# A change to a kernel

A Trainium2 kernel in raw Bass. Each change is traced through the code before it is run; then its result is given, and at the end why.

## The inputs

From the reference program:

~~~python
D_MODEL = 1024
BATCH = 1
SEQ = 256
DEPTH = 2
DEC_BATCH = 8
DEC_SEQ = 4
PAST_LEN = 2048
PAGE_SIZE = 128
N_EVEN = (DEPTH + 1) // 2
N_ODD = DEPTH // 2
CONV_W = 4
EPS = 1e-6
D_RNN = D_MODEL
LRU_BLOCKS = 8
LRU_BW = D_RNN // LRU_BLOCKS
LRU_C = 8.0
D_INNER = 2 * D_MODEL
SSD_HEADDIM = 64
SSD_HEADS = D_INNER // SSD_HEADDIM
SSD_GROUPS = 4
SSD_HPG = SSD_HEADS // SSD_GROUPS
SSD_STATE = 128
SSD_CONV_DIM = D_INNER + 2 * SSD_GROUPS * SSD_STATE
SSD_IN_DIM = D_INNER + SSD_CONV_DIM + SSD_HEADS
SSD_CHUNK = 128
N_MEM = 256
MEM_HEADS = 4
MEM_HD = D_MODEL // MEM_HEADS
D_FF = 2816
N_EXPERTS = 8
TOP_K = 2
D_FF_EXPERT = 3584
kernel_name = 'hybrid_rglru_ssd_memxattn_decode_step'
~~~

The reference program's inputs, by name, type and shape:

~~~text
x_prompt: float32 [1, 256, 1024]
x_sample: float32 [8, 4, 1024]
state_lru_h: float32 [1, 8, 1024]
state_lru_conv: float32 [1, 8, 3, 1024]
state_ssd: float32 [1, 8, 32, 64, 128]
state_ssd_conv: float32 [1, 8, 3, 3072]
cache_mem_k: float32 [2, 8, 256, 4, 256]
cache_mem_v: float32 [2, 8, 256, 4, 256]
mem_prompt: float32 [1, 256, 1024]
norm_mix: float32 [2, 1024]
norm_mem: float32 [2, 1024]
norm_memkv: float32 [2, 1024]
norm_ffn: float32 [2, 1024]
norm_final: float32 [1024]
lru_w_in: float32 [1, 1024, 2048]
lru_conv_w: float32 [1, 4, 1024]
lru_conv_b: float32 [1, 1024]
lru_w_a: float32 [1, 8, 128, 128]
lru_b_a: float32 [1, 1024]
lru_w_x: float32 [1, 8, 128, 128]
lru_b_x: float32 [1, 1024]
lru_lam: float32 [1, 1024]
lru_w_out: float32 [1, 1024, 1024]
ssd_w_in: float32 [1, 1024, 5152]
ssd_conv_w: float32 [1, 4, 3072]
ssd_conv_b: float32 [1, 3072]
ssd_dt_bias: float32 [1, 32]
ssd_a_log: float32 [1, 32]
ssd_d: float32 [1, 32]
ssd_norm_g: float32 [1, 2048]
ssd_w_out: float32 [1, 2048, 1024]
mem_w_q: float32 [2, 1024, 1024]
mem_w_k: float32 [2, 1024, 1024]
mem_w_v: float32 [2, 1024, 1024]
mem_w_o: float32 [2, 1024, 1024]
ffn_w1: float32 [1, 1024, 2816]
ffn_w3: float32 [1, 1024, 2816]
ffn_w2: float32 [1, 2816, 1024]
moe_router: float32 [1, 1024, 8]
moe_w1: float32 [1, 8, 1024, 3584]
moe_w3: float32 [1, 8, 1024, 3584]
moe_w2: float32 [1, 8, 3584, 1024]
~~~

## The kernel

This version passes the check below. Parts that the changes do not touch are left out, as marked.

~~~python
from contextlib import ExitStack
import concourse.bass as bass
from concourse import mybir
F32 = mybir.dt.float32
F32R = mybir.dt.float32r
I32 = mybir.dt.int32
ALU = mybir.AluOpType
ACT = mybir.ActivationFunctionType
AX = mybir.AxisListType
P = 128
D = 1024
KD = D // P
# ... lines 13 to 25 left out
MH = 4
NMEM = 256
FF = 2816
KF = FF // P
NE = 8
ROWS_BLOCKS = 3 * NE + 3
FIRST_BLOCK = (1, NE + 2)
FE = 3584
KFE = FE // P
FB = FE // 512
EPS = 1e-6
NEVER = -2.0 ** 60
CH = 1024
RAW = 7
HL = 7
CPE = 3 * KFE
# ... lines 42 to 48 stand in the diff
                  ("ident", 128), ("tri", 128), ("tri_s", 32), ("last", 128), ("last_s", 32),
                  ("is_last", 8), ("in_seq", 8), ("ones", 128), ("before", 128),
                  ("lower", 64), ("ebase", 8), ("eps", 1), ("first", 128), ("iota", 128)]:
# ... lines 52 to 57 stand in the diff
GATES = [4, 1, 1, 2, 2, 2, 1, 1, 2]
assert sum(GATES) == KI
SOON, SOON_AT = 3, 10
HOMES = 4
def plan():
    def memory(l):
        q = [(("k", l, j), "dve", 1) for j in range(KD)]
        for nb in range(2):
            q += [(("v", l, nb, 0), "act", 3), (("v", l, nb, 1), "act", 1)]
# ... lines 67 to 73 stand in the diff
        p += [(("r", j), "act", int(j == 0)), (("i", j), "act", int(j == 0))]
        if j in KEYS_AFTER:
            p += memory(1)[KEYS_AFTER[j]:KEYS_AFTER[j] + 1]
    p += memory(1)[EARLY:]
    p += [(("lru out", j), "dve", 1) for j in range(KD)]
    def attention(l):
        q = second([(("q", l, j), "dve", 1) for j in range(KD)], ("norm", 3 * l + 1))
        q += [(("scores", l, h), "act", 0) for h in range(MH)]
        for b in range(NB):
            if b == NB // 2:
                q += [(("probs", l, i), "dve", 0) for i in range(4)]
            q += [(("s scores", l, b), "act" if b == NB - 1 else None, 2)]
        q += [(("o", l, j), "dve", 0) for j in range(KD)]
        q += [(("s probs", l), "act", 0)]
        q += [(("s o", l, b), "act" if b == NB - 1 else None, 2) for b in range(NB)]
        return q + [(("s o turn", l), "dve", 0)] + [(("mem out", l, j), "dve", 1) for j in range(KD)]
# ... lines 90 to 93 left out
    p += second(up, ("norm", 2))
    p += [(("f2", j), "dve", -(-KF * (j + 1) // 8) + KF * j // -8) for j in range(KD)]
    p += [(("norm", 3), "act", 0)] + [(("xbc", c), "act", 1) for c in range(3)] + [("dt t", "act", 0), ("dt", "dve", 0)]
# ... lines 97 to 128 left out
    p += [("norm t", "act", 0), ("logits", "dve", 0)]
# ... lines 130 to 143 left out
    at, free = [], {}
# ... lines 145 to 165 left out
NRING = len(RING)
# ... lines 167 to 169 left out
def build_program(nc, t):
    NEED = []
# ... lines 172 to 186 left out
    with ExitStack() as ctx:
        def sem(name):
            return ctx.enter_context(nc.semaphore(name))
        base = -(-nc.sbuf_base // 64) * 64
        arena = nc.alloc_sbuf_tensor("arena", [P, (nc.sbuf_usable_end - base) // 4 - 64], F32)
        def at(name, shape, dtype, offset):
            return nc.alloc_sbuf_tensor_at(name, [P] + shape, dtype, offset=offset, align_bytes=4)
# ... lines 194 to 200 left out
        S = [area + i * SLOT for i in range(11)]
# ... lines 202 to 208 left out
        small = at("small", [NSMALL], F32, o_small)
        def par(name):
            a, n = SMALL[name]
            return small[:, a:a + n]
        ident, tri, ones = par("ident"), par("tri"), par("ones")
        eps = par("eps")
        h = at("h", [KD, NT], F32, S[0])
        h_hi = at("h_hi", [KD, NT], F32R, S[1])
        h_lo = at("h_lo", [KD, NT], F32R, S[2])
        rt = at("rt", [NT], F32, tail)
        small_t = at("small_t", [NT], F32, tail)
        rs = at("rs", [NT], F32, tail + NT * 4)
        nc8 = at("nc8", [KD], F32, tail + 2 * NT * 4)
        sp = at("sp", [6, 96], F32, tail + 2 * NT * 4 + 64)
        dt_off = tail + 2 * NT * 4 + 64 + 6 * 96 * 4
        dt = at("dt", [3, HEADS], F32, dt_off)
        adt = at("adt", [3, HEADS], F32, dt_off + 384)
        acs = at("acs", [3 * HEADS], F32, dt_off + 2240)
        nacs = at("nacs", [2, HEADS], F32, dt_off + 768)
        dec = at("dec", [2, HEADS], F32, dt_off + 2240 + 384)
# ... lines 229 to 235 stand in the diff
        kmem = [at(f"kmem{l}", [KD, NMEM], F32, (S[9], S[1])[l]) for l in range(2)]
        vmem = [at(f"vmem{l}", [2, D], F32, S[8]) for l in range(2)]
        rmt = at("rmt", [NMEM + 2], F32, dt_off + 1472)
        rm = at("rm", [NMEM + 2], F32, dt_off + 2560)
        assert dt_off + 2560 + (NMEM + 2) * 4 <= end
        gate = at("gate", [KD, NT], F32, S[3])
        conv = at("conv", [KD, PADW], F32, S[9])
        conv_t = at("conv_t", [2, PADW], F32, S[0])
        xc = at("xc", [KD, NT], F32, S[5])
        xc_hi = at("xc_hi", [KD, NT], F32R, S[6])
        xc_lo = at("xc_lo", [KD, NT], F32R, S[7])
        rg = at("rg", [KD, NT], F32, S[8])
        ig = at("ig", [KD, NT], F32, S[2])
        decay = at("decay", [KD, NT], F32, S[0])
        expm = at("expm", [KD, NT], F32, S[9])
# ... lines 251 to 257 left out
        kt = at("kt", [KD, NMEM], F32, S[4])
        vt = at("vt", [2, D], F32, S[5])
        pr = at("pr", [8, NMEM], F32, S[6])
        prs = at("prs", [NMEM], F32, S[3])
# ... lines 262 to 266 left out
        so = at("so", [NMEM], F32, S[3] + 4096)
# ... lines 268 to 342 left out
        row = at("row", [3, NE], F32, o_r + 2144)
        far = at("far", [2, 3, NE], F32, o_r + 2240)
        msk = at("msk", [3, NE], F32, o_r + 2432)
        own_row = at("own_row", [2, 3], F32, o_r + 2528)
        row_i = at("row_i", [2, 3], I32, o_r + 2592)
        g12 = at("g12", [2, 3], F32, o_r + 2656)
        ss = at("ss", [3], F32, o_r + 2720)
        rms = at("rms", [3], F32, o_r + 2752)
        inv = at("inv", [3], F32, o_r + 2784)
        rms_tok = at("rms_tok", [3], F32, o_r + 2816)
        rs_tok = at("rs_tok", [3], F32, o_r + 2848)
        sel0 = at("sel0", [3, P], F32, o_g)
        cmax = at("cmax", [1], F32, o_r + 3008)
        cmax_i = at("cmax_i", [1], I32, o_r + 3072)
        assert o_r + 3104 <= tail
        ps = ctx.enter_context(nc.psum_tensor("ps", [P, 8, 512], F32))
# ... lines 359 to 364 stand in the diff
        kv_out = sem("kv_out")
        k1_out = sem("k1_out")
        kv_in = sem("kv_in")
        out_done = sem("out_done")
        x_out = sem("x_out")
        hi_done = sem("hi_done")
        lo_done = sem("lo_done")
        full = sem("full")
        act_freed = sem("act_freed")
        dve_freed = sem("dve_freed")
        chain = sem("chain")
        sq_done = sem("sq_done")
        h_done = sem("h_done")
        hh_done = sem("hh_done")
        hl_done = sem("hl_done")
# ... lines 380 to 477 left out
        REST_USES = 16 * sum(place == ("split", 0) for place in PLACE)
        X_BANK = [0, 1, 2, 3, 4, 7]
        VIRTUAL = [(0, NE), (NE, 2 * NE)]
# ... lines 481 to 514 left out
                cap = min(cap, ORDER[NEED[g]])
            if key[0] == "s o turn":
                cap = min(cap, ORDER[NEED[g]] + 1)
            AHEAD.append(min(ORDER[NEED[g]] + HL - 1, cap))
            assert AHEAD[g] >= ORDER[NEED[g]]
        def landing(i):
            kind, n = PLACE[i]
            if kind == "ring":
                return landed[n % RAW], 16 * (n // RAW + 1)
            s = n if kind == "split" else RAW + n
            same = (("split", s), ("soon", s - RAW), ("home", s - RAW))
            return rest_landed[s], 16 * (1 + sum(PLACE[k] in same for k in range(i)))
        def landing_place(i):
            kind, n = PLACE[i]
            if kind == "soon":
                return soon[:, SOON - 1 - n, :]
# ... lines 531 to 536 stand in the diff
            return buf.rearrange("p (b x) -> p b x", x=n * 32 + TS)[:, :, 0:n * 32] \
                .rearrange("p b (j s) -> p b j s", s=32)[:, :, :, 0:TS]
        def by_sequence(ap3):
            return ap3.rearrange("p j (b t) -> p b j t", t=TS)
        def samples(ap2, width, first, n):
            return ap2.rearrange("p (b w) -> p b w", w=width)[:, :, first:first + n]
        def overflow(eng):
            eng.wait_ge(cnt_done, 1)
# ... lines 545 to 552 stand in the diff
                    sp.wait_ge(y_done, KD)
                else:
                    sp.wait_ge(y_done, KD + GROUPS)
                    sp.wait_ge(full, KEY["state", 1, GROUPS - 1] + 1)
                first = NEED[KEY["s scores", l, 0]] - 2
                for k in range(first, first + HOMES):
                    sp.dma_start(landing_place(k), t["stream"][k, :, :]).then_inc(landing(k)[0], 16)
            for i in range(NSTAT):
                kind, n = PLACE[i]
                if TAKER[i] == KEY["xbc", SOON_AT]:
                    sp.wait_ge(full, KEY["f2", KD - 1] + 1)
                    for k in STATE_CHUNK[:SOON]:
                        sp.dma_start(landing_place(k), t["stream"][k, :, :]).then_inc(landing(k)[0], 16)
                for l in range(2):
                    if TAKER[i] == KEY["q", l, 3]:
                        keys_home(l)
                if kind in ("soon", "home"):
                    continue
                if kind == "split":
                    sp.wait_ge(full, CHUNK_GROUP[CHUNK_OF[SPLIT_BEFORE[i]]] + 1)
                elif n >= RAW:
                    before = RING[n - RAW]
                    if HALVED[before]:
                        sp.wait_ge(lo_done, ORDER[before] + 1)
                    else:
                        sp.wait_ge(full, TAKER[before] + 1)
# ... lines 579 to 585 stand in the diff
                with sp.Fori(0, VIRTUAL[c][1] // NE) as turn:
                    with sp.Fori(0, NE) as e:
                        for p in range(CPE):
                            src = t["experts"][bass.ds(e * CPE + p, 1), :, :].rearrange("a p n -> p (a n)")
                            sp.wait_ge(s.lo, turn * (NE * CPE) + e * CPE + p + 1)
                            sp.dma_start(raw[:, (NRING + p) % RAW, :], src) \
                                .then_inc(s.landed[(NRING + p) % RAW], 16)
            sp.wait_ge(lo_done, NSPLIT)
            experts(0)
            over = overflow(sp)
            with sp.If(over > P):
                experts(1)
                sp.nop()
            sp.nop()
        @block.scalar
        def _(act):
            ptr = [0]
            def hi_upto(n):
                while ptr[0] < min(n, NSPLIT):
                    o = ptr[0]
                    k = CHUNK_OF[o]
                    act.wait_ge(*landing(k))
                    if o >= HL:
                        act.wait_ge(full, max(CHUNK_GROUP[CHUNK_OF[o - HL]], AS_IS_BEFORE.get(o, 0)) + 1)
                    act.activation(w_hi[:, o % HL, :], landing_place(k), ACT.Copy).then_inc(hi_done, 1)
                    ptr[0] += 1
            def ready(key, n=512, rows=P):
                g = KEY[key]
                hi_upto(AHEAD[g])
                act.wait_ge(full, g + 1)
                return bank(g, n, rows)
            def squares_and_hi(wait_tile, src, sq, hi, gain, first=0, last=KD):
                for j in range(first, last):
                    wait_tile(j)
                    act.activation(sq[:, j, :], src[:, j, :], ACT.Square).then_inc(sq_done, 1)
                    if gain is not None:
                        act.activation(hi[:, j, :], src[:, j, :], ACT.Identity, scale=gain[:, j:j + 1]) \
                            .then_inc(hh_done, 1)
            def residual(key, gain):
                def wait_tile(j):
                    hi_upto(AHEAD[KEY[key + (j,)]])
                    act.wait_ge(dve_freed, FREED[KEY[key + (j,)]][1])
                squares_and_hi(wait_tile, x, h, h_hi, gain)
            def root(key, buf, n):
                b = ready(key, n)
                act.activation(buf[:, 0:n], b, ACT.Sqrt, bias=eps[:, 0:1], scale=1.0 / D).then_inc(act_freed, 1)
            def few(key, cols):
                b = ready(key + " t", NT, cols)
                act.activation(small_t[0:cols, :], b, ACT.Copy).then_inc(act_freed, 1)
            def values(l):
                for nb in range(2):
                    for m in range(2):
                        b = ready(("v", l, nb, m))
                        act.activation(vmem[l][:, m, nb * 512:(nb + 1) * 512], b, ACT.Identity,
                                       scale=rm[:, NMEM + m:NMEM + m + 1]).then_inc(act_freed, 1)
                act.wait_ge(act_freed, FREED[KEY["v", l, 1, 1]][1])
# ... lines 642 to 663 stand in the diff
            act.wait_ge(dve_freed, FREED[KEY["k", 0, KD - 1]][1])
            act.dma_start(t["out_k"][0], kmem[0][:, :, :]).then_inc(kv_out, 16)
            act.wait_ge(rs_done, 1)
            values(0)
            act.wait_ge(sp_abs, 1)
            act.activation(sp[:, 1, 0:KD], sp[:, 0, 0:KD], ACT.Exp, scale=-1.0).then_inc(sp_exp, 1)
            act.wait_ge(sp_sum, 1)
            act.activation(sp[:, 3, 0:KD], sp[:, 2, 0:KD], ACT.Ln).then_inc(sp_ln, 1)
            root(("norm", 0), rt, NT)
            for j in range(KD):
                hi_upto(AHEAD[KEY["gate", j]])
                act.wait_ge(dve_freed, FREED[KEY["gate", j]][1])
                act.activation(gate[:, j, :], gate[:, j, :], ACT.Gelu_apprx_tanh).then_inc(gelu_done, 1)
            def first_tap(j):
                hi_upto(AHEAD[KEY["xb", j]])
# ... lines 679 to 681 left out
                act.activation(conv_t[:, j % 2, 0:PADW - CW + 1], conv[:, j, 0:PADW - CW + 1], ACT.Identity,
                               scale=par("lru_cw")[:, 4 * j:4 * j + 1], bias=par("lru_cb")[:, j:j + 1]) \
                    .then_inc(tap_done, 1)
            first_tap(0)
            def sigmoids(first, last):
                for j in range(first, last):
# ... lines 688 to 691 left out
            for j in range(KD):
                if j + 1 < KD:
                    first_tap(j + 1)
                hi_upto(AHEAD[KEY["xb", min(j + 2, KD - 1)]])
# ... lines 696 to 702 left out
            for j in range(KD):
                hi_upto(ORDER[NEED[KEY["k", 1, EARLY]]] + 3 + j)
                for k in (2 * (j % 4), 2 * (j % 4) + 1):
                    if j < 4:
                        act.activation(decay[:, k, :], rg[:, k, :], ACT.Exp, scale=nc8[:, k:k + 1]) \
                            .then_inc(a_done, 1)
                        act.wait_ge(xi_done, k + 1)
                        act.activation(tanh[:, k, :], rg[:, k, :], ACT.Tanh, scale=nc8[:, k:k + 1]) \
                            .then_inc(e2_done, 1)
                    else:
                        act.wait_ge(q_done, k + 1)
                        act.activation(expm[:, k, :], expm[:, k, :], ACT.Sqrt, scale=-1.0).then_inc(root_done, 1)
            hi_upto(ORDER[NEED[KEY["v", 1, 0, 0]] - 3] + HL)
            act.wait_ge(dve_freed, FREED[KEY["k", 1, KD - 1]][1])
            act.dma_start(t["out_k"][1], kmem[1][:, :, :]).then_inc(k1_out, 16)
            for j in range(KD):
                act.wait_ge(y_done, j + 1)
                if j == KD // 2:
                    hi_upto(ORDER[NEED[KEY["v", 1, 0, 0]] - 3] + HL + 1)
# ... lines 722 to 724 left out
            residual(("lru out",), gains("g_mem", 0))
            def attention(l):
                root(("norm", 3 * l + 1), rt, NT)
                hi_upto(AHEAD[KEY["q", l, KD - 1]])
# ... lines 729 to 732 left out
                for hd in range(MH):
                    b = ready(("scores", l, hd))
                    act.wait_ge(max_done, 5 * l + hd + 1)
                    for tt in range(2):
                        k = 2 * hd + tt
                        a = act.activation(pr[:, k, :], b[:, tt * NMEM:(tt + 1) * NMEM], ACT.Exp,
                                           bias=nmx[:, k:k + 1], scale=1.0 / 16, accum_out=rsum[:, k:k + 1])
                    a.then_inc(act_freed, 1)
                b = ready(("s scores", l, NB - 1), NMEM)
                act.wait_ge(max_done, 5 * l + 5)
                act.activation(prs[:, :], b, ACT.Exp, bias=nmx[:, 8:9], scale=1.0 / 16, accum_out=rsum[:, 8:9]) \
# ... lines 744 to 747 left out
                b = ready(("s probs", l), NMEM)
# ... lines 749 to 755 left out
                b = ready(("s o", l, NB - 1), NMEM)
                act.activation(so[:, :], b, ACT.Copy).then_inc(act_freed, 1)
                b = ready(("s o turn", l), NMEM)
# ... lines 759 to 761 left out
            residual(("mem out", 0), gains("g_ffn", 0))
            root(("norm", 2), rt, NT)
# ... lines 764 to 766 left out
            for f in range(KF):
                hi_upto(AHEAD[KEY["f1", f]])
# ... lines 769 to 773 left out
                hi_upto(AHEAD[KEY["f3", f]])
# ... lines 775 to 777 left out
            root(("norm", 3), rt, NT)
            for j in range(KD):
                act.wait_ge(h_done, j + 1)
                act.activation(h_hi[:, j, :], h[:, j, :], ACT.Copy).then_inc(hh_done, 1)
            def step_sizes():
                few("dt", HEADS)
                hi_upto(AHEAD[KEY["dt"]])
                act.wait_ge(sp_abs, 2)
                act.activation(sp[:, 1, :], sp[:, 0, :], ACT.Exp, scale=-1.0).then_inc(sp_exp, 1)
                act.activation(last_dec[:, :], par("a_log"), ACT.Exp).then_inc(alog_exp, 1)
                act.wait_ge(sp_sum, 2)
                act.activation(sp[:, 3, :], sp[:, 2, :], ACT.Ln).then_inc(sp_ln, 1)
# ... lines 790 to 793 left out
            for c in range(NXBC):
# ... lines 795 to 803 left out
                act.activation(cv_t[:, c % 2, 0:PADW - CW + 1], cv[:, c % 3, 0:PADW - CW + 1], ACT.Identity,
                               scale=par("ssd_cw")[:, 4 * c:4 * c + 1], bias=par("ssd_cb")[:, c:c + 1]) \
# ... lines 806 to 834 left out
            def send(b):
                hi_upto(AHEAD[KEY["s state", b, GROUPS - 1]])
# ... lines 837 to 877 left out
            act.activation(grt[:, :], b, ACT.Sqrt, bias=eps[:, 0:1], scale=GROUPS / DI).then_inc(act_freed, 1)
# ... lines 879 to 882 left out
            residual(("ssd out",), gains("g_mem", 1))
            attention(1)
            residual(("mem out", 1), None)
            b = ready("norm t", 3)
            act.activation(rms_tok[:, 0:2], b[:, 0:2], ACT.Sqrt, bias=eps[:, 0:1], scale=1.0 / D)
            act.activation(rms_tok[0:32, 2:3], b[0:32, 2:3], ACT.Sqrt, bias=eps[0:32, 0:1], scale=1.0 / D) \
                .then_inc(act_freed, 1)
            act.wait_ge(rs_done, 7)
            for i in range(6):
                rows = TOK[i // 2][1]
                b = ready(("ht", i), rows=rows)
                act.activation(htok[0:rows, i // 2, (i % 2) * 512:(i % 2 + 1) * 512], b, ACT.Identity,
                               scale=rs_tok[0:rows, i // 2:i // 2 + 1]).then_inc(act_freed, 1)
# ... lines 896 to 898 left out
            def experts(c):
                s = PASSES[c]
                def hi(e, p):
                    slot = (NRING + p) % RAW
                    first = 16 * ((NRING + p) // RAW) if c == 0 else REST_USES + 16 * (p // RAW)
                    act.wait_ge(s.landed[slot], e * (16 * CPE // RAW) + first + 16)
# ... lines 905 to 951 left out
            for m, (c0, n) in enumerate(TOK):
# ... lines 953 to 956 left out
                act.activation(rms[0:n, m:m + 1], ss[0:n, m:m + 1], ACT.Sqrt, bias=eps[0:n, 0:1], scale=1.0 / D) \
# ... lines 958 to 963 left out
        def _(dve):
            ptr, steps = [0], [0]
            def lo_upto(n):
                while ptr[0] < min(n, NSPLIT):
                    o = ptr[0]
                    k = CHUNK_OF[o]
                    dve.wait_ge(hi_done, o + 1)
                    dve.tensor_tensor(w_lo[:, o % HL, :], landing_place(k),
                                      w_hi[:, o % HL, :].bitcast(F32), ALU.subtract).then_inc(lo_done, 1)
                    ptr[0] += 1
# ... lines 974 to 977 left out
            def ready(key, n=512, rows=P):
                g = KEY[key]
                lo_upto(behind(g))
                dve.wait_ge(full, g + 1)
                return bank(g, n, rows)
            def act_read(key):
                lo_upto(behind(KEY[key]))
# ... lines 985 to 991 left out
            def scaled_lo(lo, src, gain, hi, j, count):
                dve.wait_ge(hh_done, count)
                dve.scalar_tensor_tensor(lo[:, j, :], src[:, j, :], gain[:, j:j + 1], hi[:, j, :].bitcast(F32),
                                         ALU.mult, ALU.subtract).then_inc(hl_done, 1)
# ... lines 996 to 998 left out
            def residual(key, gain, count=None):
                for j in range(KD):
                    b = ready(key + (j,), NT)
                    dve.tensor_tensor(x[:, j, :], x[:, j, :], b, ALU.add).then_inc(dve_freed, 1)
                    if gain is not None and j:
                        scaled_lo(h_lo, x, gain, h_hi, j - 1, count + j)
                    if key == ("mem out", 1):
                        dve.wait_ge(dve_freed, FREED[KEY[key + (j,)]][1])
                        dve.tensor_scalar(hx[:, j, :], x[:, j, :], gains("g_ffn", 1)[:, j:j + 1], None,
                                          ALU.mult).then_inc(h_done, 1)
                    if (key, j) == (("mem out", 1), 1):
                        lo_upto(NSPLIT)
                        dve.wait_ge(lo_done, NSPLIT)
                        dve.engine_nop().then_inc(PASSES[0].lo, RAW)
                if gain is not None:
                    scaled_lo(h_lo, x, gain, h_hi, KD - 1, count + KD)
            def gains(name, l):
                return par(name)[:, l * KD:(l + 1) * KD]
            def softplus(z, n, turn):
                dve.scalar_tensor_tensor(sp[:, 0, 0:n], z, -1.0, z, ALU.mult, ALU.max).then_inc(sp_abs, 1)
                dve.wait_ge(sp_exp, turn)
                dve.tensor_scalar(sp[:, 2, 0:n], sp[:, 1, 0:n], 1.0, None, ALU.add).then_inc(sp_sum, 1)
                dve.wait_ge(sp_sum, turn)
                link(dve.tensor_scalar(sp[:, 4, 0:n], sp[:, 2, 0:n], -1.0, None, ALU.add))
                link(dve.tensor_scalar(sp[:, 5, 0:n], sp[:, 4, 0:n], 0.0, None, ALU.is_equal))
                link(dve.tensor_tensor(sp[:, 4, 0:n], sp[:, 4, 0:n], sp[:, 5, 0:n], ALU.add))
                link(dve.reciprocal(sp[:, 4, 0:n], sp[:, 4, 0:n]))
                dve.wait_ge(sp_ln, turn)
                link(dve.tensor_tensor(sp[:, 5, 0:n], sp[:, 3, 0:n], sp[:, 5, 0:n], ALU.add))
                link(dve.tensor_tensor(sp[:, 5, 0:n], sp[:, 5, 0:n], sp[:, 4, 0:n], ALU.mult))
                link(dve.tensor_tensor(sp[:, 5, 0:n], sp[:, 5, 0:n], sp[:, 1, 0:n], ALU.mult))
                link(dve.scalar_tensor_tensor(z, z, 0.0, sp[:, 5, 0:n], ALU.max, ALU.add))
            def conv_tile(out, src, tmp, w, done):
                n = PADW - CW + 1
                for k in range(1, CW - 1):
                    link(dve.scalar_tensor_tensor(tmp[:, 0:n], src[:, k:k + n], w[:, k:k + 1], tmp[:, 0:n],
                                                  ALU.mult, ALU.add))
                k = CW - 1
                dve.scalar_tensor_tensor(out[:, 0:SEQ], src[:, k:k + SEQ], w[:, k:k + 1], tmp[:, 0:SEQ],
                                         ALU.mult, ALU.add)
                dve.scalar_tensor_tensor(out[:, SEQ:NT].rearrange("p (b w) -> p b w", w=TS),
# ... lines 1040 to 1050 stand in the diff
            def key_tile(l, j, ahead=None):
                g = KEY["k", l, j]
                lo_upto(behind(g) if ahead is None else ahead)
                dve.wait_ge(full, g + 1)
                b = bank(g, NMEM)
                dve.tensor_tensor(kmem[l][:, j, :], b, rm[:, 0:NMEM], ALU.mult).then_inc(dve_freed, 1)
            for j in range(KD):
# ... lines 1058 to 1064 stand in the diff
            link(dve.tensor_scalar(nc8[:, :], par("lam"), -1.0, None, ALU.mult))
            softplus(nc8[:, :], KD, 1)
            dve.tensor_scalar(nc8[:, :], nc8[:, :], -8.0, None, ALU.mult).then_inc(c8_done, 1)
            act_read(("norm", 0))
            inverse(0)
            dve.wait_ge(kv_out, 32)
            for j in range(KD):
                b = ready(("gate", j), NT)
                dve.tensor_tensor(gate[:, j, :], b, rs[:, :], ALU.mult).then_inc(dve_freed, 1)
            dve.wait_ge(cinit, 1)
            def conv_lo(j):
                dve.wait_ge(xch_done, j + 1)
                lo_half(xc_lo[:, j, :], xc[:, j, :], xc_hi[:, j, :], xcl_done)
            def conv_input(j):
                b = ready(("xb", j), NT)
                dve.tensor_tensor(conv[:, j, CW - 1:PS0], b[:, 0:SEQ], rs[:, 0:SEQ], ALU.mult)
# ... lines 1081 to 1100 left out
            for j in range(KD):
                lo_upto(taken + 3 + j)
# ... lines 1103 to 1129 left out
            lo_upto(v_taken + HL - 1)
            for j in range(KD + 1):
                if j == KD // 2:
                    lo_upto(v_taken + HL)
# ... lines 1134 to 1138 left out
            residual(("lru out",), gains("g_mem", 0), 3 * KD)
            def attention(l):
                act_read(("norm", 3 * l + 1))
# ... lines 1142 to 1153 left out
                dve.tensor_tensor(pr[:, 0:8, :], pr[:, 0:8, :],
                                  rinv[:, 0:8].unsqueeze(2).broadcast_to([P, 8, NMEM]), ALU.mult) \
# ... lines 1156 to 1159 left out
                b = ready(("s scores", l, NB - 1), NMEM)
# ... lines 1161 to 1169 left out
                b = ready(("s o turn", l), NMEM)
# ... lines 1171 to 1175 left out
            residual(("mem out", 0), gains("g_ffn", 0), 4 * KD)
            act_read(("norm", 2))
# ... lines 1178 to 1195 left out
            act_read(("norm", 3))
            inverse(3)
            for k in range(KD + 1):
                if k < KD:
                    dve.scalar_tensor_tensor(h[:, k, :], x[:, k, :], gains("g_mix", 1)[:, k:k + 1], rs[:, :],
                                             ALU.mult, ALU.mult).then_inc(h_done, 1)
                if k:
                    dve.wait_ge(hh_done, 5 * KD + k)
# ... lines 1204 to 1390 left out
            residual(("ssd out",), gains("g_mem", 1), 6 * KD)
            attention(1)
            residual(("mem out", 1), None)
            dve.wait_ge(full, KEY["norm t"] + 1)
            link(dve.memset(lg[:, :, :], 0.0))
            act_read("norm t")
# ... lines 1397 to 1510 left out
        def _(pe):
# ... lines 1512 to 1551 left out
            def norm(key, i):
                out = open_group(key, NT)
                pe.wait_ge(acc_done, (KD - 1) * (i + 2))
                close(pe.matmul(out, ones, rt[:, :], start=True, stop=True))
            def few(key, w, cols):
                out = open_group(key + " t", NT, cols)
                w = w.rearrange("p (k m) -> p k m", k=KD)
                for k in range(KD):
                    pe.wait_ge(h_done, (0 if key == "dt" else KD) + k + 1)
                    a = pe.matmul(out, w[:, k, :], h[:, k, :], start=(k == 0), stop=(k == KD - 1))
                close(a)
                pe.wait_ge(act_freed, FREED[KEY[key + " t"]][1])
                out = open_group(key, 3 * cols)
                for m, (c0, n) in enumerate(TOK):
                    a = pe.transpose(out[0:n, cols * m:cols * (m + 1)], small_t[0:cols, c0:c0 + n],
                                     ident[0:cols, 0:cols])
                close(a)
# ... lines 1569 to 1575 stand in the diff
                        for m in range(2):
                            a = pe.matmul(out[:, NMEM + m:NMEM + m + 1], rt[:, m * P:(m + 1) * P], ones[:, 0:1],
                                          start=True, stop=True)
                        close(a)
            def values(l):
                for nb in range(2):
                    outs = [open_group(("v", l, nb, m)) for m in range(2)]
                    for c in range(4):
                        hi, lo = weights(NEED[KEY["v", l, nb, 1]] - 4 + c)
                        for kk in range(2):
                            w = slice(kk * 512, (kk + 1) * 512)
                            ka = 2 * c + kk
                            for m in range(2):
                                a = mm3(outs[m], mem_hi[l][:, ka, m * P:(m + 1) * P],
# ... lines 1590 to 1596 stand in the diff
                square(("gate", j), h_hi, h_lo, NT, hl_done if j == 0 else None, 2 * KD)
                if j == 0:
                    norm(("norm", 0), 0)
            for j in range(KD):
                square(("xb", j), h_hi, h_lo)
            for j in range(KD):
                pe.wait_ge(xcl_done, j + 1)
                for kind in ("r", "i"):
                    product((kind, j), [(NEED[KEY[kind, 0]] - 1, j, j)], xc_hi, xc_lo)
                if j in KEYS_AFTER:
                    keys(1, [KEYS_AFTER[j]])
            keys(1, range(EARLY, KD))
            values(1)
            for j in range(KD):
                square(("lru out", j), xc_hi, xc_lo, NT, yl_done if j == 0 else None)
            def attention(l):
                for j in range(KD):
                    square(("q", l, j), h_hi, h_lo, NT, hl_done if j == 0 else None, (3 + 3 * l) * KD)
                    if j == 0:
                        norm(("norm", 3 * l + 1), 3 * l + 1)
                pe.wait_ge(dve_freed, FREED[KEY["q", l, KD - 1]][1])
                pe.wait_ge(kv_in, 32 * (l + 1))
                for hd in range(MH):
                    out = open_group(("scores", l, hd))
                    for tt in range(2):
                        for dd in range(2):
                            j = 2 * hd + dd
                            a = pe.matmul(out[:, tt * NMEM:(tt + 1) * NMEM], q[:, j, tt * P:(tt + 1) * P],
# ... lines 1625 to 1627 left out
                out_s = claim(("s scores", l, NB - 1), NMEM)
                for b in range(NB):
# ... lines 1630 to 1641 left out
                    for dd in range(2):
                        keys_b = as_is(NEED[KEY["s scores", l, b]] - 2 + dd)
                        for hd in range(MH):
                            col = (b * KD + 2 * hd + dd) * 32
                            a = pe.matmul(out_s[32 * hd:32 * hd + 32, :], qm[:, col:col + 32],
                                          keys_b[:, hd * NMEM:(hd + 1) * NMEM],
# ... lines 1648 to 1657 left out
                out = open_group(("s probs", l), NMEM)
# ... lines 1659 to 1662 left out
                out_o = claim(("s o", l, NB - 1), NMEM)
                pe.wait_ge(sh_done, 2 + 3 * l)
                for b in range(NB):
                    count(("s o", l, b))
                    for m in range(2):
                        values_b = as_is(NEED[KEY["s o", l, b]] - 2 + m)
                        for hd in range(MH):
                            col = (b * MH + hd) * 32
                            a = pe.matmul(out_o[32 * hd:32 * hd + 32, :], pm[:, m, col:col + 32],
                                          values_b[:, hd * NMEM:(hd + 1) * NMEM],
                                          start=(b == 0 and m == 0), stop=(b == NB - 1 and m == 1))
                    close(a)
                out = open_group(("s o turn", l), NMEM)
# ... lines 1676 to 1680 left out
                for j in range(KD):
                    square(("mem out", l, j), att_hi, att_lo)
            attention(0)
            for f in range(KF):
                square(("f1", f), h_hi, h_lo, NT, hl_done if f == 0 else None, 4 * KD)
                if f == 0:
                    norm(("norm", 2), 2)
                square(("f3", f), h_hi, h_lo)
            pe.wait_ge(fl_done, KF)
            first = NEED[KEY["f2", 0]] - -(-KF // 8)
            for j in range(KD):
                product(("f2", j), [(first + (j * KF + k) // 8, (j * KF + k) % 8, k) for k in range(KF)],
# ... lines 1693 to 1724 left out
            norm(("norm", 3), 3)
# ... lines 1726 to 1866 left out
            for g, qd in enumerate(quads):
                close(pe.matmul(outs[g], par("first")[qd, :], grs[qd, :], start=True, stop=True))
# ... lines 1869 to 1885 left out
            sums = open_group("norm t", 3)
# ... lines 1887 to 1900 left out
            def rows_of_h(first, last):
                for i in range(first, last):
# ... lines 1903 to 1996 left out
        def _(pool):
# ... lines 1998 to 2008 left out
            pool.wait_ge(full, KEY["mem norm"] + 1)
            add_squares(0, h)
            pool.wait_ge(small_in, 16)
# ... lines 2012 to 2038 left out
            def zero_attention(l):
                pool.wait_ge(full, KEY["norm", 3 * l + 1] + 1)
# ... lines 2041 to 2051 left out
            pool.wait_ge(full, KEY["mem out", 0, KD - 1] + 1)
# ... lines 2053 to 2129 left out
            def experts(c):
                s = PASSES[c]
                nv, first = VIRTUAL[c][1], FIRST_BLOCK[c]
                if c:
                    pool.wait_ge(PASSES[0].gather, VIRTUAL[0][1] + 1)
                    pool.dma_start(xs[:, :], t["x_rows"][first, :, :]).then_inc(s.rows, 16)
                with pool.Fori(0, nv) as e:
                    pool.wait_ge(s.gather, e + 1)
                    after = t["x_rows"][bass.ds(e + (first + 1), 1), :, :].rearrange("a p n -> p (a n)")
                    pool.dma_start(xs[:, :], after).then_inc(s.rows, 16)
                    pool.wait_ge(s.ye, e + 1)
                    before = t["y_rows"][bass.ds(e + (first - 1), 1), :, :].rearrange("a p n -> p (a n)")
# ... lines 2142 to 2145 left out
                pool.dma_start(t["y_rows"][first + nv - 1, :, :], ye[:, :]).then_inc(s.y_out, 16)
# ... lines 2147 to 2160 left out
            with pool.Else():
                bring_back(FIRST_BLOCK[1] - 1)
                pool.nop()
            pool.nop()
def small_inputs(np, a):
    s = np.zeros((P, NSMALL), np.float32)
    def put(name, v):
        at, n = SMALL[name]
        v = np.asarray(v)
        s[:v.shape[0], at:at + n] = v.reshape(v.shape[0], n)
    def tiles(v):
        v = np.asarray(v)
        v = v.reshape(v.shape[:-1] + (-1, P))
        return np.moveaxis(v, (-1, -2), (0, 1))
    def gains(v):
# ... lines 2176 to 2182 stand in the diff
    put("b_a", tiles(a["lru_b_a"][0]))
    put("b_x", tiles(a["lru_b_x"][0]))
    put("lam", tiles(a["lru_lam"][0]))
    put("h_prev", tiles(a["state_lru_h"][0]))
    put("lru_prev", tiles(a["state_lru_conv"][0]))
    put("ssd_cw", tiles(a["ssd_conv_w"][0]))
    put("ssd_cb", tiles(a["ssd_conv_b"][0]))
    put("ssd_g", tiles(a["ssd_norm_g"][0]))
    put("ssd_d", tiles(np.repeat(np.asarray(a["ssd_d"][0]), 64)))
    put("dt_b", np.broadcast_to(np.asarray(a["ssd_dt_bias"][0]), (P, HEADS)))
    put("a_log", np.broadcast_to(np.asarray(a["ssd_a_log"][0]), (P, HEADS)))
    put("router", np.asarray(a["moe_router"][0]).reshape(KD, P, NE).transpose(1, 0, 2))
    put("w_dt", np.asarray(a["ssd_w_in"][0])[:, DI + NXBC * P:].reshape(KD, P, HEADS).transpose(1, 0, 2))
    i = np.arange(P)
    j = np.arange(32)
    j4 = np.arange(P) % 32
    put("ident", np.eye(P))
    put("iota", np.broadcast_to(np.arange(P)[None], (P, P)))
    put("first", np.broadcast_to(np.arange(P)[:, None] % 32 == 0, (P, P)))
    put("tri", i[:, None] <= i[None])
    put("tri_s", (j4[:, None] <= j[None]) & (j4[:, None] // TS == j[None] // TS))
    put("last", np.broadcast_to(i[:, None] == P - 1, (P, P)))
    put("last_s", j[:, None] == TS * (j[None] // TS) + TS - 1)
    put("is_last", j[:, None] == TS * np.arange(NB)[None] + TS - 1)
    put("in_seq", j4[:, None] // TS == np.arange(NB)[None])
    put("ones", np.ones((P, P)))
    put("before", i[:, None] < i[None])
    e = np.arange(NE)
    put("ebase", np.broadcast_to(P * (e[None] + 1), (P, NE)))
    put("lower", np.broadcast_to((e[None] < e[:, None])[None], (P, NE, NE)))
    put("eps", np.full((P, 1), EPS))
    return s
def stream_inputs(np, a):
    def columns(w):
        w = np.asarray(w)
        k, n = w.shape
        return w.reshape(k // P, P, n // P, P).transpose(2, 1, 0, 3).reshape(n // P, P, k)
    def flat(w):
        w = columns(w)
        n, _, k = w.shape
        w = w.reshape(n, P, k // P, P).transpose(0, 2, 1, 3).reshape(-1, 8, P, P)
        return w.transpose(0, 2, 1, 3).reshape(-1, P, CH)
    def rows(w):
        w = np.asarray(w)
        k, n = w.shape
        w = w.reshape(k // (2 * P), 2, P, n // 512, 512)
        return w.transpose(3, 0, 2, 1, 4).reshape(-1, P, CH)
    def keys(c):
        c = np.asarray(c).reshape(NB, NMEM, MH, 2, P)
        return c.transpose(0, 3, 4, 2, 1).reshape(-1, P, CH)
    def values(c):
        return np.asarray(c).reshape(-1, P, CH)
    def memory(l):
        return [columns(a["mem_w_k"][l]), rows(a["mem_w_v"][l])]
    parts = memory(0) + [columns(a["lru_w_in"][0])]
    keys_1, values_1 = memory(1)
    for w in ("lru_w_a", "lru_w_x"):
        parts += [np.asarray(a[w][0]).transpose(1, 0, 2).reshape(1, P, CH)]
# ... lines 2241 to 2246 left out
    parts += [np.stack([w1, w3], 1).reshape(-1, P, CH), flat(a["ffn_w2"][0])]
# ... lines 2248 to 2250 left out
    state = np.asarray(a["state_ssd"][0]).reshape(NB, 2, 16 * 64, P).transpose(0, 1, 3, 2)
# ... lines 2252 to 2256 left out
    stream = np.concatenate(parts)
    assert stream.shape == (NSTAT, P, CH), stream.shape
    experts = np.empty((NE, CPE, P, CH), np.float32)
    for e in range(NE):
        up = experts[e, :8 * FB].reshape(FB, 2, 4, P, CH)
        up[:, 0] = rows(a["moe_w1"][0][e]).reshape(FB, 4, P, CH)
        up[:, 1] = rows(a["moe_w3"][0][e]).reshape(FB, 4, P, CH)
        experts[e, 8 * FB:] = np.asarray(a["moe_w2"][0][e]).reshape(KFE, P, CH)
    return stream, experts.reshape(NE * CPE, P, CH)
OUTS = {"out_x": (NT, D), "out_k": (2, P, KD, NMEM), "out_v": (2, P, 2, D),
        "out_lru_h": (P, KD, 1 + NB), "out_lru_c": (P, KD, 27), "out_ssd_c": (P, NXBC, 27),
        "out_ssd_p": (P, DI), "out_ssd_s": (NB, 2, P, CH)}
def kernel(**inputs):
    import numpy as np
    import concourse.bacc as bacc
    from concourse.bass_utils import run_bass_kernel_spmd
    a = {k: np.asarray(v) for k, v in inputs.items()}
    stream, experts = stream_inputs(np, a)
    def feature_major(v):
        return np.ascontiguousarray(v.reshape(v.shape[0], KD, P).transpose(2, 1, 0))
# ... lines 2277 to 2283 stand in the diff
    }
    nc = bacc.Bacc("TRN2", target_bir_lowering=False, num_devices=1)
    t = {k: nc.dram_tensor(f"in_{k}", v.shape, F32, kind="ExternalInput").ap() for k, v in arrays.items()}
    t.update({k: nc.dram_tensor(k, s, F32, kind="ExternalOutput").ap() for k, s in OUTS.items()})
    t.update({k: nc.dram_tensor(k, (ROWS_BLOCKS, P, D), F32, kind="Internal").ap() for k in ("x_rows", "y_rows")})
    build_program(nc, t)
    r = run_bass_kernel_spmd(nc, [{f"in_{k}": v for k, v in arrays.items()}], core_ids=[0]).results[0]
    def tokens(v):
        return np.asarray(v).transpose(2, 1, 0).reshape(v.shape[2], -1)
    out = np.asarray(r["out_x"])
    lru_h, lru_c, ssd_c = tokens(r["out_lru_h"]), tokens(r["out_lru_c"]), tokens(r["out_ssd_c"])
    mem_k = np.stack([tokens(r["out_k"][l]) for l in range(2)]).reshape(2, 1, NMEM, MH, 256)
    mem_v = np.asarray(r["out_v"]).transpose(0, 2, 1, 3).reshape(2, 1, NMEM, MH, 256)
    ssd_p = np.asarray(r["out_ssd_p"]).T.reshape(1, 1, HEADS, 64, P)
    ssd_s = np.asarray(r["out_ssd_s"]).transpose(0, 1, 3, 2).reshape(1, NB, HEADS, 64, P)
    return (out[:SEQ].reshape(1, SEQ, D), out[SEQ:].reshape(NB, TS, D),
            lru_h[:1].reshape(1, 1, D), lru_c[:3].reshape(1, 1, 3, D), ssd_p, ssd_c[:3].reshape(1, 1, 3, NXBC * P),
            mem_k, mem_v,
            lru_h[1:].reshape(1, NB, D), lru_c[3:].reshape(1, NB, 3, D), ssd_s,
            ssd_c[3:].reshape(1, NB, 3, NXBC * P))
~~~

## The check

Each version is built for the chip and then run in the instruction-level simulator with its race detector on. The run must end, and the outputs must be finite and agree with the reference within bounds. A version can fail by a data race, a semaphore race, a deadlock, NaN or inf, wrong values, a read of memory that it has not written, or a refusal by the build. The simulator fills memory that was never written with NaN and refuses most reads of bytes that still belong to an earlier tile.

## Change 1, to the kernel above

~~~diff
--- before.py
+++ after.py
@@ -42,7 +42,7 @@
 assert CPE % RAW == 0 and CPE % HL == 0
 SMALL = {}
 _at = 0
-for _name, _n in [("g_mix", 16), ("g_mem", 16), ("g_memkv", 16), ("g_ffn", 16),
+for _name, _n in [("g_mix", 16), ("g_mem", 16), ("g_ffn", 16),
                   ("lru_cw", 32), ("lru_cb", 8), ("b_a", 8), ("b_x", 8), ("lam", 8), ("h_prev", 64),
                   ("lru_prev", 192), ("ssd_cw", 96), ("ssd_cb", 24), ("ssd_g", 16), ("ssd_d", 16),
                   ("dt_b", 32), ("a_log", 32), ("router", 64), ("w_dt", 256),
@@ -52,6 +52,7 @@
     SMALL[_name] = (_at, _n)
     _at += _n
 NSMALL = _at
+NORM_BEHIND = 3
 EARLY = 2
 KEYS_AFTER = {2: 0, 4: 1}
 SAMPLE_AT = 7
@@ -67,7 +68,8 @@
         return q
     def second(q, key):
         return q[:1] + [(key, "act", 0)] + q[1:]
-    p = second(memory(0), "mem norm")
+    first = memory(0)
+    p = first[:NORM_BEHIND] + [("mem norm", "act", 0)] + first[NORM_BEHIND:]
     p += second([(("gate", j), "dve", 1) for j in range(KD)], ("norm", 0))
     p += [(("xb", j), "dve", 1) for j in range(KD)]
     for j in range(KD):
@@ -229,7 +231,9 @@
         cdec = at("cdec", [HEADS], F32, dt_off + 1024)
         last_dec = at("last_dec", [HEADS], F32, dt_off + 1152)
         assert dt_off + 2880 <= end, (dt_off + 2880, end)
-        memx = at("memx", [KD, NMEM], F32, S[5])
+        memx_g = at("memx_g", [2 * KD + KD * NMEM], F32, S[5])
+        memx = at("memx", [KD, NMEM], F32, S[5] + 2 * KD * 4)
+        MEM_HALF = 2 * KD + KD // 2 * NMEM
         memsq = at("memsq", [KD, NMEM], F32, S[3])
         mem_hi = [at(f"mem_hi{l}", [KD, NMEM], F32R, (S[6], S[4])[l]) for l in range(2)]
         mem_lo = [at(f"mem_lo{l}", [KD, NMEM], F32R, (S[7], S[10] + 1024)[l]) for l in range(2)]
@@ -359,6 +363,7 @@
         small_in = sem("small_in")
         x_in = sem("x_in")
         mem_in = sem("mem_in")
+        warm = sem("warm")
         prev_in = sem("prev_in")
         landed = [sem(f"landed{s}") for s in range(RAW)]
         rest_landed = [sem(f"rest_landed{s}") for s in range(2 * HL)]
@@ -531,6 +536,8 @@
             if kind == "home":
                 return homes[n][:, :]
             return rest[:, n, :] if kind == "split" else raw[:, n % RAW, :]
+        def mem_gains(l):
+            return memx_g[:, l * KD:(l + 1) * KD]
         def bank(g, n=512, rows=P):
             return ps[0:rows, BANK[g], 0:n]
         def own(buf, n):
@@ -545,8 +552,7 @@
             return eng.value_load(cmax_i[0:1, 0:1], min_val=0, max_val=NT)
         @block.sync
         def _(sp):
-            sp.dma_start(memx[:, :, :], t["mem"]).then_inc(mem_in, 16)
-            sp.dma_start(small[:, :], t["small"]).then_inc(small_in, 16)
+            sp.dma_start(memx_g[:, 0:MEM_HALF], t["mem"][:, 0:MEM_HALF]).then_inc(mem_in, 16)
             def keys_home(l):
                 if l == 0:
                     sp.wait_ge(full, KEY["v", 1, 1, 1] + 1)
@@ -579,7 +585,11 @@
                     if before in STATE_CHUNK:
                         sp.wait_ge(sn_dec, STATE_CHUNK.index(before) + 1)
                 sp.dma_start(landing_place(i), t["stream"][i, :, :]).then_inc(landing(i)[0], 16)
+                if i == 0:
+                    sp.dma_start(memx_g[:, MEM_HALF:], t["mem"][:, MEM_HALF:]).then_inc(mem_in, 16)
                 if i == 2:
+                    sp.dma_start(small[:, :], t["small"]).then_inc(small_in, 16)
+                if i == 3:
                     sp.dma_start(x[:, :, :], t["x"]).then_inc(x_in, 16)
             def experts(c):
                 s = PASSES[c]
@@ -642,22 +652,27 @@
                 act.dma_start(t["out_v"][l], vmem[l][:, :, :]).then_inc(kv_out, 16)
             def gains(name, l):
                 return par(name)[:, l * KD:(l + 1) * KD]
+            act.wait_ge(warm, 1)
+            act.activation(rmt[:, 0:1], rm[:, 0:1], ACT.Sqrt)
             act.wait_ge(mem_in, 16)
-            act.wait_ge(small_in, 16)
             for j in range(KD):
+                if j == 1:
+                    hi_upto(1)
+                if j == KD // 2:
+                    act.wait_ge(mem_in, 32)
                 act.activation(mem_hi[0][:, j, :], memx[:, j, :], ACT.Identity,
-                               scale=gains("g_memkv", 0)[:, j:j + 1]).then_inc(hh_done, 1)
-                if j == 3:
-                    hi_upto(1)
+                               scale=mem_gains(0)[:, j:j + 1]).then_inc(hh_done, 1)
+            hi_upto(2)
             for j in range(KD):
                 act.activation(memsq[:, j, :], memx[:, j, :], ACT.Square).then_inc(sq_done, 1)
+            act.wait_ge(small_in, 16)
             root("mem norm", rmt, NMEM + 2)
             for j in range(KD):
                 hi_upto(AHEAD[KEY["k", 0, j]])
                 if j < 4:
                     for k in (2 * j, 2 * j + 1):
                         act.activation(mem_hi[1][:, k, :], memx[:, k, :], ACT.Identity,
-                                       scale=gains("g_memkv", 1)[:, k:k + 1]).then_inc(hh_done, 1)
+                                       scale=mem_gains(1)[:, k:k + 1]).then_inc(hh_done, 1)
                 else:
                     act.wait_ge(x_in, 16)
                     squares_and_hi(lambda j: None, x, h, h_hi, gains("g_mix", 0), 2 * j - 8, 2 * j - 6)
@@ -1040,11 +1055,14 @@
                                          samples(src[:, PS0:PADW], TS + CW - 1, k, TS), w[:, k:k + 1],
                                          samples(tmp[:, PS0:PADW], TS + CW - 1, 0, TS),
                                          ALU.mult, ALU.add).then_inc(done, 1)
+            dve.memset(rm[:, 0:1], 1.0).then_inc(warm, 1)
+            for j in range(KD):
+                scaled_lo(mem_lo[0], memx, mem_gains(0), mem_hi[0], j, j + 1)
+                if j == 0:
+                    lo_upto(1)
+                if j == 5:
+                    lo_upto(2)
             dve.wait_ge(small_in, 16)
-            for j in range(KD):
-                scaled_lo(mem_lo[0], memx, gains("g_memkv", 0), mem_hi[0], j, j + 1)
-                if j == 4:
-                    lo_upto(1)
             act_read("mem norm")
             link(dve.reciprocal(rm[:, :], rmt[:, :]))
             dve.engine_nop().then_inc(rs_done, 1)
@@ -1058,7 +1076,7 @@
                 key_tile(0, j)
                 for k in (2 * (j % 4), 2 * (j % 4) + 1):
                     if j < 4:
-                        scaled_lo(mem_lo[1], memx, gains("g_memkv", 1), mem_hi[1], k, KD + k + 1)
+                        scaled_lo(mem_lo[1], memx, mem_gains(1), mem_hi[1], k, KD + k + 1)
                     else:
                         scaled_lo(h_lo, x, gains("g_mix", 0), h_hi, k, 2 * KD + k + 1)
             lo_upto(AHEAD[KEY["v", 0, 1, 1]])
@@ -1569,7 +1587,8 @@
             def keys(l, js):
                 for j in js:
                     square(("k", l, j), mem_hi[l], mem_lo[l], NMEM, hl_done if j == 0 else None, KD * l)
-                    if l == 0 and j == 0:
+                    if l == 0 and j == NORM_BEHIND - 1:
+                        pe.wait_ge(small_in, 16)
                         out = open_group("mem norm", NMEM + 2)
                         pe.wait_ge(acc_done, KD - 1)
                         pe.matmul(out[:, 0:NMEM], ones, rt[:, 0:NMEM], start=True, stop=True)
@@ -1590,7 +1609,6 @@
                                         mem_lo[l][:, ka, m * P:(m + 1) * P], hi[:, w], lo[:, w], ka == 0, ka == KD - 1)
                                 if ka == KD - 1:
                                     close(a)
-            pe.wait_ge(small_in, 16)
             keys(0, range(KD))
             values(0)
             for j in range(KD):
@@ -2176,7 +2194,6 @@
         return np.asarray(v).reshape(-1, P).T
     put("g_mix", gains(a["norm_mix"]))
     put("g_mem", gains(a["norm_mem"]))
-    put("g_memkv", gains(a["norm_memkv"]))
     put("g_ffn", gains(a["norm_ffn"]))
     put("lru_cw", tiles(a["lru_conv_w"][0]))
     put("lru_cb", tiles(a["lru_conv_b"][0]))
@@ -2277,7 +2294,8 @@
     arrays = {
         "stream": stream, "experts": experts, "small": small_inputs(np, a),
         "x": feature_major(np.concatenate([a["x_prompt"][0], a["x_sample"].reshape(NB * TS, D)])),
-        "mem": feature_major(a["mem_prompt"][0]),
+        "mem": np.ascontiguousarray(np.concatenate(
+            [a["norm_memkv"].reshape(2 * KD, P).T, feature_major(a["mem_prompt"][0]).reshape(P, KD * NMEM)], 1)),
         "g_fin": np.ascontiguousarray(np.broadcast_to(a["norm_final"][None], (P, D))),
         "ssd_prev": np.ascontiguousarray(
             a["state_ssd_conv"][0].reshape(NB, 3, NXBC, P).transpose(3, 2, 0, 1)),
~~~

### Trace

1. The hunks, in order.
- `SMALL` loses `g_memkv` (16 columns), so later offsets move down.
- `plan()` moves "mem norm" from group 1 to group 3 (`NORM_BEHIND = 3`).
- `memx_g` (2064 floats) sits at `S[5]`, with `memx` 64 bytes inside it and `MEM_HALF = 16 + 4*256 = 1040`.
- There is a new semaphore `warm` and a helper `mem_gains(l)`.
- SP loads `memx_g` in two DMAs, both incrementing `mem_in`. `small` moves to after chunk 2 and `x` to after chunk 3.
- ACT gets a warm-up `Sqrt` from `rm` into `rmt`, waits for `mem_in` at 16 and at 32, and waits for `small_in` later.
- DVE gets the memset of `rm`, uses `mem_gains`, and has moved `lo_upto` calls and a moved wait for `small_in`.
- PE runs "mem norm" after key tile 2, with its `small_in` wait there.
- The host drops `g_memkv` and builds `mem` as [gains | mem].

2. Host layout and space. The gains are `norm_memkv.reshape(16, P).T`, giving [128, 16], with column l*8+j holding feature j*128+p of layer l. `mem_gains(l)` takes columns l*8 to l*8+8, so the columns match. The rest is 8*256 = 2048 columns, total 2064. The tile is 8256 bytes. A slot already holds `h`, 8*288*4 = 9216 bytes at `S[0]`, with `h_hi` at `S[1]`, so a slot is at least that and the tile fits. `MEM_HALF` ends after tile j=3, so ACT's `mem_in` wait of 32 at `j == KD // 2` sits exactly where the second half begins. The layout closes.

3. Warm-up. `dve.memset(rm[:, 0:1], 1.0).then_inc(warm, 1)` writes the operand, and `act.wait_ge(warm, 1)` precedes `act.activation(rmt[:, 0:1], rm[:, 0:1], ACT.Sqrt)`. Could the later `reciprocal(rm, rmt)` overwrite `rm` while ACT reads it? The reciprocal follows `act_read("mem norm")`, whose name and other uses point to the root's `act_freed`. ACT runs its queue in strict FIFO order (the Trainium skill, the TensorE page), and the root comes after the warm-up. Both operands are in SBUF and legal for the engine. This suspicion closes, apart from the left-out body of `act_read`.

4. Can the early conversions deadlock? ACT does j=0 (`hh_done` 1), then `hi_upto(1)`: it waits for chunk 0 and sets `hi_done` to 1. DVE does `scaled_lo` j=0 on `hh_done >= 1`, then `lo_upto(1)` on `hi_done >= 1`. ACT does not depend on DVE there. At j=4 ACT waits for `mem_in` at 32, which needs only the SP queue. After j=7 `hi_upto(2)` sets `hi_done` to 2. DVE at j=5 needs `hh_done` 6 and then `hi_done` 2, and ACT reaches that. Indices 0 and 1 are below HL=7, so no `full` wait applies. No cycle here.

5. Order of groups. The plan now begins k0, k1, k2, mem norm, k3. PE's `keys(0, range(KD))` closes "mem norm" when `j == NORM_BEHIND - 1`, that is after k2, which matches. Does k2's weight chunk get its halves before ACT and DVE block on the norm? On ACT, `ready` calls `hi_upto(AHEAD[g])` before its `full` wait, and AHEAD is ORDER[NEED]+6 unless capped, beyond three. A conversion at o=7 would wait for its landing and for the group that used chunk 0, which PE closes first. On DVE, `act_read` calls `lo_upto(behind(g))`; the body of `behind` is left out, so that part is not settled on the page. Nothing printed shows a cycle.

6. Moved waits. PE dropped `pe.wait_ge(small_in, 16)` at its head. The key matmuls read `mem_hi`, `mem_lo` and weights, not `small`; `ones` is first read in "mem norm", now behind its own wait. ACT's first use of `small` is `eps` in `root`, after its wait. DVE's `lam` use follows its wait. DVE's read of `memx` is ordered through `hh_done`, because ACT read the same tile after its `mem_in` wait. These close provided ACT's `mem_in` waits mean what they are meant to mean.

7. The two loads, traced on SP:
- `sp.dma_start(memx_g[:, 0:MEM_HALF], ...).then_inc(mem_in, 16)` is issued first.
- In the loop at i=0, the stream chunk is issued. It is the first chunk; a ring chunk with n below RAW takes no wait branch (the `PLACE` lines themselves are left out).
- Straight after, `if i == 0: sp.dma_start(memx_g[:, MEM_HALF:], ...).then_inc(mem_in, 16)`.

No instruction on SP between the two waits for `mem_in` or for anything that ACT does after its first `mem_in` wait. Both loads are therefore in flight together on one semaphore, values 0 to 32.

8. Is `act.wait_ge(mem_in, 16)` a proof that the first half landed? The Trainium skill, the DMA page, says each participating engine posts its own +1, that completion is not FIFO per issuing engine, and that two DMAs in flight on one semaphore can let the earlier threshold pass before the earlier DMA has landed. For example, 10 increments of the first load and 6 of the second make 16 while 6 engines still owe data of columns 0 to 1039. ACT would then read `memx[:, 0, :]` and `mem_gains(0)` in bytes still being written. Could the chunk between them separate the two? It uses `landed[...]` and is not waited on by SP. The suspicion is not closed: the wait for 16 can be met by different increments. The wait for 32 is sound, since only the full total reaches it.

9. Comparison with other shared counters. `kv_out` receives two DMAs before its printed wait, which is for 32, the total of those two. `landed` reuses a slot only after its use, in the chunk loop through `full` or `lo_done`, and for a state chunk `sn_dec` as well. So the intermediate threshold on `mem_in` is new with this change; the earlier code had a single DMA there.

10. Weighing. Space, host layout, warm-up, group order and the `small_in` moves hold as far as printed. The fault is the wait at `mem_in` 16 with two unordered DMAs incrementing it; it exists on every schedule, and it is met at ACT's first real load. A data race on `memx_g` is the consequence, but the ambiguous semaphore wait comes first. The left-out `behind` leaves only a minor chance of a hang. The forecast is a semaphore race on `mem_in`.

Verdict before the run: it fails with a semaphore race (chance of passing: 10 in 100).

### Result

The version read memory that it had not written, or went out of bounds.

~~~text
RuntimeError: Attempt to read data for sbuf tensor memx_71 (id: 29) accessed memory that's potentially conflicting with
  - memx_g_70 (line 195, 
~~~

## Trying a fix

The message, cut after "line 195,", refuses a read through `memx_71` (id 29) because it conflicts with `memx_g_70`; line 195 most likely is the allocation inside `at`. Both DMAs write the handle `memx_g`, 2064 floats from `S[5]`. ACT then reads `memx`, a second tensor allocated 64 bytes into the same bytes and never written under its own name. The changed `memx = at(...)` line sets this off. The repair must make every read use the written tensor, so `memx` becomes a rearranged view of columns 16 to 2063, keeping the layout. Independently, step 8's objection holds: `mem_in` at 16 can mix increments of two loads in flight. The second load therefore needs its own semaphore, waited for at `j == KD // 2`.

~~~diff
--- before.py
+++ after.py
@@ -233,5 +233,5 @@
         assert dt_off + 2880 <= end, (dt_off + 2880, end)
         memx_g = at("memx_g", [2 * KD + KD * NMEM], F32, S[5])
-        memx = at("memx", [KD, NMEM], F32, S[5] + 2 * KD * 4)
+        memx = memx_g[:, 2 * KD:2 * KD + KD * NMEM].rearrange("p (k n) -> p k n", n=NMEM)
         MEM_HALF = 2 * KD + KD // 2 * NMEM
         memsq = at("memsq", [KD, NMEM], F32, S[3])
@@ -364,4 +364,5 @@
         x_in = sem("x_in")
         mem_in = sem("mem_in")
+        mem_rest = sem("mem_rest")
         warm = sem("warm")
         prev_in = sem("prev_in")
@@ -587,5 +588,5 @@
                 sp.dma_start(landing_place(i), t["stream"][i, :, :]).then_inc(landing(i)[0], 16)
                 if i == 0:
-                    sp.dma_start(memx_g[:, MEM_HALF:], t["mem"][:, MEM_HALF:]).then_inc(mem_in, 16)
+                    sp.dma_start(memx_g[:, MEM_HALF:], t["mem"][:, MEM_HALF:]).then_inc(mem_rest, 16)
                 if i == 2:
                     sp.dma_start(small[:, :], t["small"]).then_inc(small_in, 16)
@@ -660,5 +661,5 @@
                     hi_upto(1)
                 if j == KD // 2:
-                    act.wait_ge(mem_in, 32)
+                    act.wait_ge(mem_rest, 16)
                 act.activation(mem_hi[0][:, j, :], memx[:, j, :], ACT.Identity,
                                scale=mem_gains(0)[:, j:j + 1]).then_inc(hh_done, 1)
~~~

Gains and memory tiles now have one written owner, and each half has a full-count wait of 16 before ACT reads it. DVE follows through `hh_done`. The view has 8 * 256 = 2048 columns and takes no further space. One semaphore is added, which the limit should bear. The remaining risks are a left-out use of `memx` that needs a tensor handle, and a hang hidden in the moved norm through `behind`; both look small beside the two closed faults. Chance of passing: 85 in 100.

The patched version passed the check.

The pass confirms that the build and the run accept `memx` as a view of `memx_g`. It was not run on a chip. The patch removes the reported conflict and keeps the split load and the layout. The view hunk leaves every address as it was, so for the program it only quiets the check. The semaphore hunks mend the fault that a chip could meet. The semaphore hunks were not tested alone, so no run shows that the check would have reported `mem_in`; the view hunk was not tested alone either. The left-out lines on the paths taken, among them the body of `behind`, were exercised by the run but cannot be checked from the printed code.

## Why change 1 failed

The deciding rule is the check's: bytes are read under the tensor that last wrote them, or through a view of it, and an equal address is not enough. It comes from the check's text on bytes that still belong to an earlier tile, and from the message. The earlier kernel was protected because its load wrote `memx[:, :, :]` itself. By the code's offsets, the two names would not harm a chip.

The count on `mem_in` is a different fault, which by the Trainium skill's page on DMA does matter on a chip. No run reported it.

The trace in hindsight. Step 2 stopped short, though its sums are right. It added up the columns and bytes of `memx_g`, wrote "The layout closes", and took an address match as enough. It never asked under which tensor the bytes are written, although the diff shows both the writes to `memx_g` and the reads of `memx`.

Step 6 repeated the omission. Its ordering of DVE's read of `memx` by `hh_done` is right, but its closing proviso names only the `mem_in` waits, and order does not give ownership.

Step 10 therefore forecast the wrong failure. The `mem_in` finding of steps 7 and 8 is sound by the skill's page on DMA, and the patched version gives each load its own semaphore. "On every schedule" holds for the ambiguity, not for a stale read.

To carry over. When a change merges a buffer into a larger one and keeps the old name as a second allocation at an offset, check that the bytes read through each name were last written through that same tensor or a view of it. Matching addresses do not satisfy this checker.
